# Two-block transformer with mixed attention, gated FFN and mixture of experts

A Trainium2 kernel in Tile, and a series of changes to it. Each change is traced through the code, then its result is given.

The kernel runs 256 tokens of width 1024 through two blocks: attention heads, output projection, gated FFN with a short convolution, then modulated attention and routed experts. Weights arrive by DMA as chunks; `split` turns each unit into a high and a low part in one of the three `WHL` buffers, and three matmuls per product accumulate in a PSUM bank. `turn_block` closes a projection, normalises the rows, transposes them and writes the next `h` pair, following a step string whose dots call a fill function. Every buffer and bank tag has one slot, so a new tile waits until every access to the old one is done. `pin` keeps chosen instructions in the order of the code; other ready work may move.

## The inputs

The reference program's inputs, by name, type and shape:

~~~text
x: float32 [1, 256, 1024]
attn_pre_g: float32 [1, 1024]
w_in: float32 [1, 1024, 2304]
swa_sinks: float32 [1, 8]
swa_out_g: float32 [1, 512]
diff_lq1: float32 [1, 64]
diff_lk1: float32 [1, 64]
diff_lq2: float32 [1, 64]
diff_lk2: float32 [1, 64]
diff_subln_g: float32 [1, 128]
w_out: float32 [1, 1024, 1024]
attn_post_g: float32 [1, 1024]
ffn_pre_g: float32 [1, 1024]
w_up: float32 [1, 1024, 8192]
conv_w: float32 [1, 3, 8192]
conv_b: float32 [1, 8192]
w_down: float32 [1, 4096, 1024]
ffn_post_g: float32 [1, 1024]
c_2: float32 [1, 1024]
w_ada_2: float32 [1, 1024, 6144]
b_ada_2: float32 [1, 6144]
g_mix_2: float32 [1, 1024]
w_in_2: float32 [1, 1024, 3072]
g_dil_out_2: float32 [1, 512]
g_sb_out_2: float32 [1, 512]
w_out_2: float32 [1, 1024, 1024]
g_ffn_2: float32 [1, 1024]
w_group_2: float32 [1, 1024, 4]
w_expert_2: float32 [1, 1024, 32]
w_gate_2: float32 [1, 32, 1024, 512]
w_up_2: float32 [1, 32, 1024, 512]
w_down_2: float32 [1, 32, 512, 1024]
g_final_2: float32 [1024]
~~~

## The kernel

This version passes the check below. Parts that the changes do not touch are left out, as marked.

~~~python
import math
from contextlib import ExitStack
import numpy as np
import concourse.bass as bass
import concourse.tile as tile
from concourse import mybir
F32 = mybir.dt.float32
F32R = mybir.dt.float32r
BF16 = mybir.dt.bfloat16
I32 = mybir.dt.int32
AF = mybir.ActivationFunctionType
ALU = mybir.AluOpType
AX = mybir.AxisListType
PSUM = bass.MemoryType.PSUM
D = 1024
S = 256
TB = 2
KT = 8
EPS = 1e-6
BIG = 1e30
RING = 10
H_H, H_L, QK_A, VO_A, QK_B, VO_B = range(10, 16)
WHL = (16, 17, 18)
MIX_A, ATT_P, ATT_S = 19, 20, 21
X = 22
AHEAD = len(WHL) - 1
LAG = 3
VEC = (2, 3, 6, 7, 8, 9, 4, 5)
def alibi_slopes(n):
    def pow2(m):
        start = 2.0 ** (-8.0 / m)
        return [start ** (i + 1) for i in range(m)]
# ... lines 33 to 58 left out
    def __init__(self, chunk, view, shape):
        self.chunk, self.view, self.shape = chunk, view, shape
        self.hl = None
        self.gate = None
class Chunk:
    def __init__(self, name, src):
        self.name, self.src = name, src
        self.left = 0
        self.tile = None
class AdaPart:
    def __init__(self, k, n, bank, pb, pin=True):
        self.k, self.n, self.bank, self.pb = k, n, bank, pb
        self.pin = k.pin if pin else lambda i: i
    def products(self):
        self.pa = self.k.bank(self.bank)
        for i, c in enumerate(self.k.ada_chunks[self.n]):
# ... lines 75 to 77 left out
            self.k.done(c)
    def copy(self, sp=None):
        pa = self.pa
        if sp is None:
# ... lines 82 to 84 left out
        self.pin(self.k.nc.scalar.activation(to, pa, AF.Copy))
    def sums(self):
        self.pin(self.k.mm(self.pb(), self.k.ones, self.sp, True, True))
class Kernel:
    def __init__(self, ctx, tc, a, out, stop=None):
        self.tc, self.nc, self.a, self.out, self.stop = tc, tc.nc, a, out, stop
        self.sb = ctx.enter_context(tc.tile_pool(name="sb", bufs=1))
        self.ps = ctx.enter_context(tc.tile_pool(name="ps", bufs=1, space=PSUM))
# ... lines 93 to 100 left out
    def t(self, shape, name, dtype=F32, bufs=1, tag=None):
        return self.sb.tile(shape, dtype, name=name, tag=tag or name, bufs=bufs)
    def buf(self, i, shape, dtype=F32):
        return self.sb.tile(list(shape), dtype, name=f"buf{i}", tag=f"buf{i}", bufs=1)
    def bank(self, i, shape=(128, 512)):
        return self.ps.tile(list(shape), F32, name=f"bank{i}", tag=f"bank{i}", bufs=1)
    def rbank(self, ids, shape=(128, 512)):
        k = tuple(ids)
        n = self.rot.get(k, 0)
        self.rot[k] = n + 1
        return self.bank(k[n % len(k)], shape)
    def add_chunk(self, name, src, views, shape):
        c = Chunk(name, src)
        self.chunks.append(c)
        c.left = len(views)
        return [Unit(c, v, shape) for v in views]
# ... lines 117 to 123 left out
    def give(self, *tags):
        self.free.extend(tags)
        self.pump()
    def done(self, chunk):
        chunk.left -= 1
        if not chunk.left:
            self.give(chunk.tag)
    def split(self, u, pin=lambda i: i, engine=None):
        nc = self.nc
        raw = u.view(u.chunk.tile)
        if self.next_split < 4:
            pin = self.pin
        if u.gate is not None:
            nc.gpsimd.tensor_tensor(raw, raw, u.gate(), op=ALU.mult)
        hl = self.buf(WHL[self.next_split % len(WHL)], [128, 2] + list(u.shape[1:]), F32R)
        H, L = hl[:, 0], hl[:, 1]
        pin(nc.scalar.activation(H, raw, AF.Copy))
        engine = engine or (nc.gpsimd if self.next_split < 2 else nc.vector)
        pin(engine.tensor_tensor(L, raw, H, op=ALU.subtract))
        u.hl = (H, L)
        self.done(u.chunk)
    def take(self, ahead=AHEAD):
        n = self.next_use
        while self.next_split < min(n + 1 + ahead, len(self.units)):
            u = self.units[self.next_split]
            if u.chunk.tile is None:
                assert self.next_split > n, u.chunk.name
                break
            self.split(u)
            self.next_split += 1
        self.next_use += 1
        return self.units[n].hl
    def ahead(self, pin=lambda i: i, engine=None):
        n = self.next_split
        if n < len(self.units) and n <= self.next_use + AHEAD and self.units[n].chunk.tile is not None:
            self.split(self.units[n], pin, engine)
            self.next_split += 1
    def mm(self, out, lhsT, rhs, start, stop):
        return self.nc.tensor.matmul(out, lhsT, rhs, start=start, stop=stop, skip_group_check=True)
    def tr(self, out, in_, ident):
        return self.nc.tensor.transpose(out, in_, ident)
    def pin(self, i):
        return self.tc.keep_in_program_order(i)
    def mm3(self, out, a, b, start, stop):
        self.mm(out, a[0], b[0], start, False)
        self.mm(out, a[0], b[1], False, False)
        self.mm(out, a[1], b[0], False, stop)
    def rstd(self, ss, n, width, out=None):
        nc = self.nc
        r = self.t([128, width], "rstd", bufs=4) if out is None else out
        nc.vector.tensor_scalar(r, ss, 1.0 / n, EPS, op0=ALU.mult, op1=ALU.add)
        nc.gpsimd.tensor_tensor(r, r, self.mhalf[:, :width], op=ALU.pow)
        return r
    def square_sum(self, src, acc, width):
        j = self.t([128, 512], "junk", BF16)
        self.nc.scalar.activation(j[:, :width], src, AF.Square, accum_out=acc)
    def row_rstd(self, halves, out=None, pin=lambda i: i):
        return self.root(self.squares(halves, pin), out)
    def squares(self, halves, pin):
        ss = self.t([128, 2], "ss2", bufs=2)
        j = self.t([128, 512], "junk", BF16)
        for hf in range(2):
            pin(self.nc.scalar.activation(j, halves[hf], AF.Square, scale=1.0 / 32, accum_out=ss[:, hf:hf + 1]))
        return ss
    def root(self, ss, out=None, pin=lambda i: i):
        r = self.t([128, 1], "rstd", bufs=4) if out is None else out
        pin(self.nc.vector.scalar_tensor_tensor(r, ss[:, 0:1], EPS, ss[:, 1:2], op0=ALU.add, op1=ALU.add))
        pin(self.nc.gpsimd.tensor_tensor(r, r, self.mhalf[:, :1], op=ALU.pow))
        return r
    def first_norm_T(self, x, gain, hH, hL):
        nc, pin = self.nc, self.pin
        xs = self.buf(ATT_P, [128, TB, D])
        tmp = self.buf(ATT_S, [128, 2, 2, 4, 128])
        r, pt = [], {}
        halves = [[x[:, tb, 0:512], x[:, tb, 512:1024]] for tb in range(TB)]
        ss = [self.squares(halves[tb], pin) for tb in range(TB)]
        for tb in range(TB):
            r.append(self.root(ss[tb], pin=pin))
            for hf in range(2):
                to = xs[:, tb, hf * 512:hf * 512 + 512]
                if tb and not hf:
                    pin(nc.scalar.activation(to, halves[tb][hf], AF.Copy, scale=r[tb]))
                else:
                    pin(nc.vector.tensor_scalar(to, halves[tb][hf], r[tb], None, op0=ALU.mult))
            for half in range(2):
                pt[half, tb] = self.bank(4 + 2 * half + tb, (128, 4, 128))
                xv = xs[:, tb, :].rearrange("t (p k) -> t k p", k=KT)
                for kk in range(4):
                    pin(self.tr(pt[half, tb][:, kk, :], xv[:, half * 4 + kk, :], self.ident))
        def gained(half, tb):
            ks = slice(half * 4, half * 4 + 4)
            pin(nc.vector.tensor_tensor(tmp[:, half, tb], pt[half, tb], gain[:, ks, None].to_broadcast([128, 4, 128]),
                                        op=ALU.mult))
        def high(half, tb):
            pin(nc.scalar.activation(hH[:, half * 4:half * 4 + 4, tb * 128:tb * 128 + 128], tmp[:, half, tb], AF.Copy))
        def low(half, tb):
            ks, ts = slice(half * 4, half * 4 + 4), slice(tb * 128, tb * 128 + 128)
            pin(nc.vector.tensor_tensor(hL[:, ks, ts], tmp[:, half, tb], hH[:, ks, ts], op=ALU.subtract))
        for what in 'w00 g00 h00 g10 h10 g01 h01 g11 h11 w00 l00 l01 l10 l11'.split():
            half, tb = int(what[1]), int(what[2])
            if what[0] == "w":
                self.ahead(pin)
            else:
                {"g": gained, "h": high, "l": low}[what[0]](half, tb)
    def by_k(self, acc, w, h, first):
        if first:
            for i, (n, m, ks) in enumerate(((0, 0, range(4)), (0, 0, range(4, 8)), (1, 0, range(8)), (0, 1, range(8)))):
                for k in ks:
                    self.mm(acc, w[n][:, k], h[m][:, k, :], i == 0 and k == 0, i == 3 and k == KT - 1)
        else:
            for k in range(KT):
                self.mm3(acc, (w[0][:, k], w[1][:, k]), (h[0][:, k, :], h[1][:, k, :]), k == 0, k == KT - 1)
    def proj_fm(self, h, out, banks, scale=1.0, first=False):
        w = self.take()
        acc = self.rbank(banks, (128, 256))
        self.by_k(acc, w, h, first)
        self.ahead()
        self.nc.scalar.activation(out, acc, AF.Copy, scale=scale)
    def proj_tm(self, h, out, bankpair):
        acc = [self.bank(b) for b in bankpair]
        for q in range(4):
            w = self.take()
            for kk in range(2):
                k = q * 2 + kk
                for tb in range(TB):
                    ts = slice(tb * 128, tb * 128 + 128)
                    self.mm3(acc[tb], (h[0][:, k, ts], h[1][:, k, ts]), (w[0][:, kk, :], w[1][:, kk, :]),
                             k == 0, k == KT - 1)
            if q == 3:
                for tb in range(TB):
                    self.nc.scalar.activation(out[:, tb, :], acc[tb], AF.Copy)
            yield
    def w_rows(self, src, c0, n=256):
        v = src.rearrange("(p k) c -> p k c", k=KT)[:, :, c0:c0 + n]
        def load(t):
            self.nc.sync.dma_start(t[:, :KT * n].rearrange("p (k c) -> p k c", k=KT), v)
        return load
    def w_part(self, src, c0, k0):
        v = src.rearrange("(p k) c -> p k c", k=KT)[:, k0:k0 + 4, c0:c0 + 512]
        def load(t):
            self.nc.sync.dma_start(t.rearrange("p (k c) -> p k c", k=4), v)
        return load
    def w_pair(self, src, k, part, pieces=1):
        n = src.shape[2] * k // 4
        v = src.rearrange("e (p k) c -> p e (k c)", k=k)[:, :, part * n:part * n + n]
        def load(t):
            t = t.rearrange("p (e c) -> p e c", e=2)
            for i in range(pieces):
                cs = slice(i * n // pieces, (i + 1) * n // pieces)
                self.nc.sync.dma_start(t[:, :, cs], v[:, :, cs])
        return load
    def w_tiles(self, src, r0):
        v = src[r0:r0 + 256, :].rearrange("(i p) c -> p i c", p=128)
        def load(t):
            self.nc.sync.dma_start(t.rearrange("p (i c) -> p i c", i=2), v)
        return load
    FM = [128, KT, 128]
    TM = [128, 2, 512]
    RW = [128, 1024]
    def fm_units(self, name, w, c0, n=2):
        views = [lambda t, j=j: t.rearrange("p (k c) -> p k c", k=KT)[:, :, j * 128:(j + 1) * 128] for j in range(n)]
        return self.add_chunk(name, self.w_rows(w, c0), views, self.FM)
    def first_units(self, name, w, c0):
        wv = w.rearrange("(p k) c -> p k c", k=KT)
        def load(t):
            for j in range(2):
                self.nc.sync.dma_start(t[:, j * 1024:(j + 1) * 1024].rearrange("p (k c) -> p k c", k=KT),
                                       wv[:, :, c0 + j * 128:c0 + (j + 1) * 128])
        views = [lambda t, j=j: t[:, j * 1024:(j + 1) * 1024].rearrange("p (k c) -> p k c", k=KT) for j in range(2)]
        return self.add_chunk(name, load, views, self.FM)
    def tm_units(self, name, w, c0):
# ... lines 295 to 298 left out
        return us
    def row_units(self, name, w, r0):
        views = [lambda t, j=j: t[:, j * 1024:(j + 1) * 1024] for j in range(2)]
        return self.add_chunk(name, self.w_tiles(w, r0), views, self.RW)
# ... lines 303 to 314 left out
    def add_raw(self, name, src):
        c = Chunk(name, src)
        c.left = 1
        self.chunks.append(c)
        return c
    def plan(self):
        a = self.a
        U = self.units
        self.ada_chunks = {}
        self.experts = {}
        def ada(*ns):
            for n in ns:
                self.ada_chunks[n] = [self.add_raw("ada", self.w_part(a["w_ada_2"][0], n * 512, k0)) for k0 in (0, 4)]
# ... lines 328 to 407 left out
    def col_gain(self, src, name):
        g = self.t([128, KT], name)
        self.nc.sync.dma_start(g, src.rearrange("(p k) -> p k", k=KT))
        return g
    def row_bcast(self, src, name, bufs=1, n=1024):
        g = self.t([128, n], name, bufs=bufs)
        self.nc.sync.dma_start(g, bass.AP(tensor=src.tensor, offset=src.offset, ap=[[0, 128], [1, n]]))
        return g
# ... lines 416 to 422 left out
    def scores(self, bank, q, k):
        sc = self.bank(bank, (128, 384))
        self.mm(sc[:, 0:128], q[:, 0:128], k[:, 0:128], True, True)
        self.mm(sc[:, 128:384], q[:, 128:256], k[:, 0:256], True, True)
        return sc
    def biased(self, sc, dist, slope):
        sb = self.room("s")
        self.nc.vector.scalar_tensor_tensor(sb, dist, -float(slope), sc, op0=ALU.mult, op1=ALU.add)
        return sb
    BLK = ((0, 128), (128, 384))
    def row_max(self, sb, negate):
        m = self.t([128, 2], "rowmax", bufs=4)
        for tb, (c0, c1) in enumerate(self.BLK):
            self.nc.vector.tensor_reduce(m[:, tb:tb + 1], sb[:, c0:c1], axis=AX.X, op=ALU.max, negate=negate)
        return m
# ... lines 438 to 445 left out
    def pv(self, o, pT, v):
        self.mm(o[0], pT[:, 0:128], v[0], True, True)
        self.mm(o[1], pT[:, 128:256], v[0], True, False)
        self.mm(o[1], pT[:, 256:384], v[1], False, True)
    def to_mix(self, o_sb, r, i0, n, gain, banks):
        nc = self.nc
        for tb in range(TB):
# ... lines 453 to 459 left out
            H, L = mix[:, 0, j0:j0 + n, ts], mix[:, 1, j0:j0 + n, ts]
# ... lines 461 to 468 left out
            nc.vector.tensor_tensor(L, tmp[:, :n], H, op=ALU.subtract)
    def half_out(self, o_sb, i0, gain, banks):
        ss = self.t([128, 2], "ss2", bufs=2)
        for tb in range(TB):
# ... lines 473 to 486 left out
    def h_tiles(self):
        return [self.buf(i, [128, KT, 256], F32R) for i in (H_H, H_L)]
    def att_tiles(self):
        p, w = self.buf(ATT_P, [128, 2048]), self.buf(ATT_S, [128, 2048])
        self.rooms = {"p": [p[:, i * 384:(i + 1) * 384] for i in range(4)],
                      "o": [p[:, 1536 + i * 256:1792 + i * 256].rearrange("p (b c) -> p b c", b=2) for i in range(2)],
                      "s": [w[:, i * 384:(i + 1) * 384] for i in range(2)],
                      "t": [w[:, 768 + i * 384:1152 + i * 384] for i in range(2)]}
        self.room_n = dict.fromkeys(self.rooms, 0)
    def room(self, k):
        n = self.room_n[k]
        self.room_n[k] = n + 1
        return self.rooms[k][n % len(self.rooms[k])]
    def score_pair(self, banks, qs, ks):
        sc = [self.bank(b, (128, 384)) for b in banks]
        for i in range(2):
# ... lines 503 to 505 left out
        return sc
    def swa(self, qa, ka, va, o_sb):
        nc = self.nc
        slopes = alibi_slopes(12)[:8]
# ... lines 510 to 526 left out
        def turn(j):
            for g in range(2):
                st[j + 4 * g] = self.probs_T(st[j + 4 * g], 4 + g)
        def pv(j):
            for g in range(2):
                h = j + 4 * g
                cs = slice(h * 64, h * 64 + 64)
                self.pv([o[0][:, cs], o[1][:, cs]], st.pop(h), [va[:, tb, g * 64:g * 64 + 64] for tb in range(TB)])
# ... lines 535 to 571 left out
        def turn(h):
            st[h] = self.probs_T(st[h], 4)
# ... lines 574 to 582 left out
        def out(h):
            ob, r = os.pop(h)
            self.to_mix([ob[:, 0, :], ob[:, 1, :]], [r[:, 0:1], r[:, 1:2]], 4 + h, 1, self.fg[:, 4:5], [4])
# ... lines 586 to 610 left out
    def turn_block(self, last, acc, gpost, gain, shift, h, fill, order, banks):
        nc, pin, x = self.nc, self.pin, self.x
        P, S = self.buf(ATT_P, [128, 4, 512]), self.buf(ATT_S, [128, 4, 4, 128])
        cs = [slice(hf * 512, hf * 512 + 512) for hf in range(2)]
        r = [None, None]
        ss = [None, None]
        def squares(src, tb, hf):
            if not hf:
                ss[tb] = self.t([128, 2], "ss2", bufs=2)
            j = self.t([128, 512], "junk", BF16)
            pin(nc.scalar.activation(j, src, AF.Square, scale=1.0 / 32, accum_out=ss[tb][:, hf:hf + 1]))
        def root(tb):
            r[tb] = self.t([128, 1], "rstd", bufs=4)
            pin(nc.vector.scalar_tensor_tensor(r[tb], ss[tb][:, 0:1], EPS, ss[tb][:, 1:2], op0=ALU.add, op1=ALU.add))
            pin(nc.gpsimd.tensor_tensor(r[tb], r[tb], self.mhalf[:, :1], op=ALU.pow))
        def gained(tb, hf):
            pin(nc.vector.tensor_tensor(P[:, 2 * tb + hf], acc[tb][hf], gpost[:, cs[hf]], op=ALU.mult))
        def added(tb, hf):
            xs = x[:, tb, cs[hf]]
            pin(nc.vector.scalar_tensor_tensor(xs, P[:, 2 * tb + hf], r[tb], xs, op0=ALU.mult, op1=ALU.add))
        def scaled(tb):
            pin(nc.vector.tensor_scalar(P[:, 2 * tb], x[:, tb, cs[0]], r[tb], None, op0=ALU.mult))
            if tb:
                pin(nc.scalar.activation(P[:, 2 * tb + 1], x[:, tb, cs[1]], AF.Copy, scale=r[tb]))
            else:
                pin(nc.vector.tensor_scalar(P[:, 2 * tb + 1], x[:, tb, cs[1]], r[tb], None, op0=ALU.mult))
        pt = {}
        def turned(tb):
            xv = P[:, 2 * tb:2 * tb + 2].rearrange("t h c -> t (h c)").rearrange("t (p k) -> t k p", k=KT)
            for half in range(2):
                pt[tb, half] = self.bank(banks[2 * tb + half], (128, 4, 128))
                for kk in range(4):
                    pin(self.tr(pt[tb, half][:, kk, :], xv[:, half * 4 + kk, :], self.ident))
        def modulated(tb, half):
            ks, t = slice(half * 4, half * 4 + 4), S[:, 2 * tb + half]
            pin(nc.vector.tensor_tensor(t, pt[tb, half], gain[:, ks, None].to_broadcast([128, 4, 128]), op=ALU.mult))
            if shift is not None:
                pin(nc.vector.tensor_tensor(t, t, shift[:, ks, None].to_broadcast([128, 4, 128]), op=ALU.add))
        def high(tb, half):
            ks = slice(half * 4, half * 4 + 4)
            pin(nc.scalar.activation(h[0][:, ks, tb * 128:tb * 128 + 128], S[:, 2 * tb + half], AF.Copy))
        def modulated_by_act(tb, half):
            ks, t = slice(half * 4, half * 4 + 4), S[:, 2 * tb + half]
            for i in range(4):
                k = half * 4 + i
                if shift is None:
                    pin(nc.scalar.activation(t[:, i], pt[tb, half][:, i], AF.Copy, scale=gain[:, k:k + 1]))
                else:
                    pin(nc.scalar.activation(t[:, i], pt[tb, half][:, i], AF.Identity, scale=gain[:, k:k + 1],
                                             bias=shift[:, k:k + 1]))
        def rest(tb, half):
            ks, ts = slice(half * 4, half * 4 + 4), slice(tb * 128, tb * 128 + 128)
            pin(nc.vector.tensor_tensor(h[1][:, ks, ts], S[:, 2 * tb + half], h[0][:, ks, ts], op=ALU.subtract))
        steps = {"p": last, "q": lambda tb, hf: squares(acc[tb][hf], tb, hf), "s": lambda tb, hf: squares(x[:, tb, cs[hf]], tb, hf),
                 "g": gained, "r": root, "a": added, "x": scaled, "t": turned, "h": high, "m": modulated, "n": modulated_by_act, "l": rest}
        for what in order.split():
            if what == ".":
                fill()
            else:
                steps[what[0]](*map(int, what[1:]))
    def block1(self):
        nc, a = self.nc, self.a
        h = self.h_tiles()
        s2 = self.buf(QK_A, [128, 2048])
        qa = s2[:, 0:1024].rearrange("p (j t) -> p j t", j=4)
        ka = s2[:, 1024:1280]
        vaT = s2[:, 1280:1536]
        va = s2[:, 1536:1792].rearrange("p (b c) -> p b c", b=2)
        o_sb = self.buf(VO_A, [128, 2, 512])
        qkb = self.buf(QK_B, [128, 8, 256])
        qb, kb = qkb[:, 0:4], qkb[:, 4:8]
        vb = self.buf(VO_B, [128, 2, 512])
        mixa = self.buf(MIX_A, [128, 2, 4, 256], F32R)
        self.first_norm_T(self.x, self.g_pre, h[0], h[1])
        self.att_tiles()
        self.proj_fm(h, ka, [0, 1], first=True)
        self.proj_fm(h, vaT, [0, 1], first=True)
        for j in range(4):
            self.proj_fm(h, qa[:, j, :], [0, 1], 0.125)
        pt = self.bank(4, (128, 2, 128))
        for tb in range(TB):
            self.tr(pt[:, tb, :], vaT[:, tb * 128:(tb + 1) * 128], self.ident)
        nc.vector.tensor_copy(va, pt)
        self.feature_rows()
        def qk():
            for j in range(4):
                self.proj_fm(h, qb[:, j, :], [0, 1], 0.125)
                yield
            for j in range(4):
                self.proj_fm(h, kb[:, j, :], [0, 1])
                yield
        self.mix = [mixa, None]
        self.cond()
        lp = self.t([128, 2], "lp")
        lj = self.t([128, 64], "lj", tag="diag", bufs=2)
# ... lines 706 to 711 left out
        nc.vector.tensor_scalar(self.nlam, self.nlam, -(0.8 - 0.6 * math.exp(0.0)), None, op0=ALU.add)
        interleave(self.swa(qa, ka, va, o_sb), qk(), [1, 1, 1, 0, 1, 1, 0, 1, 1, 0, 1, 0, 0])
        self.mix[1] = self.buf(QK_A, [128, 2, 4, 256], F32R)
        def rest():
            yield from self.proj_tm(h, vb, (0, 1))
            self.acc = [[self.bank(0), self.bank(1)], [self.bank(6), self.bank(7)]]
            yield from self.wout(0, 4, self.acc)
        interleave(self.diff(qb, kb, vb), rest(), [2, 1, 1, 0, 1, 0, 1, 0, 1, 0, 0, 1])
        self.conv_loads()
        for _ in self.wout(4, 6, self.acc):
            pass
    def conv_loads(self):
        nc, a = self.nc, self.a
        self.crow = self.buf(QK_B, [128, 2, 128])
        cw = a["conv_w"][0].rearrange("w (i p) -> (w i) p", p=128)
        nc.sync.dma_start(self.crow[:, 0, :], cw[0:128, :])
        nc.sync.dma_start(self.crow[0:64, 1, :], cw[128:192, :])
        nc.sync.dma_start(self.crow[64:128, 1, :], a["conv_b"][0].rearrange("(i p) -> i p", p=128))
        self.g_ffn1 = self.col_gain(a["ffn_pre_g"][0], "g_pre2")
    def conv_rows(self):
        cT = self.t([128, 256], "convT")
        pt = self.bank(5, (128, 2, 128))
        for i in range(2):
            self.tr(pt[:, i, :], self.crow[:, i, :], self.ident)
        self.nc.vector.tensor_copy(cT.rearrange("p (i c) -> p i c", i=2), pt)
        return cT
    ORDER = ("p0 q00 q01 p1 . g00 g01 r0 q10 q11 a00 s00 a01 s01 r1 g10 g11 a10 s10 r0 a11 s11 x0 t0 r1 . "
             "m00 x1 t1 h00 m01 h01 m10 h10 m11 h11 . l00 l01 l10 l11 .")
    ORDER2 = ("p0 q00 q01 p1 . g00 g01 r0 q10 q11 a00 s00 a01 s01 r1 g10 g11 a10 s10 r0 a11 s11 x0 t0 r1 . "
              "x1 t1 m00 h00 m01 n10 h10 h01 m11 h11 . l00 l10 l01 l11 .")
    def last_wout(self):
        w = [self.take(), self.take(AHEAD - 1)]
        def last(tb):
            ts = slice(tb * 128, tb * 128 + 128)
            for hf in range(2):
                cs = slice(hf * 512, hf * 512 + 512)
                for i in range(2):
                    self.mm3(self.acc[tb][hf], (self.mix[1][:, 0, 2 + i, ts], self.mix[1][:, 1, 2 + i, ts]),
                             (w[i][0][:, cs], w[i][1][:, cs]), False, i == 1)
        return last
    def fills(self, parts, steps, to=None):
        steps = steps.split("/")
        todo = {k: iter(parts) for k in "mc"}
        def fill():
            for k in steps.pop(0):
                if k in "sS":
                    self.ahead(self.pin, self.nc.gpsimd if k == "S" else self.nc.vector)
                else:
                    getattr(next(todo[k]), {"m": "products", "c": "copy"}[k])(*([to] if to is not None and k == "c" else []))
        return fill
    def ffn(self):
        nc, a = self.nc, self.a
        g_pre = self.g_ffn1
        h = self.h_tiles()
        parts = [AdaPart(self, n, 2 + n, None) for n in range(2)]
        sp = self.ada_pair()
        self.turn_block(self.last_wout(), self.acc, self.brow1, g_pre, None, h,
                        self.fills(parts, "mm/S/cc/s", sp),
                        self.ORDER, (4, 5, 0, 1))
        self.pin(nc.scalar.preload_act_table_set("gelu_apprx_tanh_and_others"))
        self.brow2 = self.row_bcast(a["ffn_post_g"][0], "brow", bufs=1)
        cT = self.conv_rows()
        acc = [[self.bank(0), self.bank(1)], [self.bank(2), self.bank(3)]]
        self.acc = acc
        conv = self.buf(ATT_P, [128, 2, 2, 256])
        gvs = self.buf(ATT_S, [128, 4, 2, 256], F32R)
        def up(i):
            u = self.bank(4 + i % 2, (128, 2, 256))
            c = conv[:, i % 2]
            for s in range(2):
                w = self.take()
                self.by_k(u[:, s, :], w, h, i + s == 0)
                if s == 0:
                    self.ahead()
            for s in range(2):
                n = s * 32 + i
                if s:
                    self.ahead()
                nc.scalar.activation(c[:, s, :], u[:, s, :], AF.Identity, scale=cT[:, 128 + n:129 + n],
                                     bias=cT[:, 192 + n:193 + n])
                nc.vector.scalar_tensor_tensor(c[:, s, 1:], u[:, s, 0:255], cT[:, 64 + n:65 + n], c[:, s, 1:],
                                               op0=ALU.mult, op1=ALU.add)
                nc.vector.scalar_tensor_tensor(c[:, s, 2:], u[:, s, 0:254], cT[:, n:n + 1], c[:, s, 2:],
                                               op0=ALU.mult, op1=ALU.add)
            nc.scalar.activation(c[:, 0, :], c[:, 0, :], AF.Gelu_apprx_tanh)
            nc.vector.tensor_tensor(c[:, 0, :], c[:, 0, :], c[:, 1, :], op=ALU.mult)
            g = gvs[:, i % 4]
            nc.scalar.activation(g[:, 0, :], c[:, 0, :], AF.Copy)
            nc.vector.tensor_tensor(g[:, 1, :], c[:, 0, :], g[:, 0, :], op=ALU.subtract)
            return g
        def down(i, g, w, tb, hfs=(0, 1)):
            ts = slice(tb * 128, tb * 128 + 128)
            for hf in hfs:
                cs = slice(hf * 512, hf * 512 + 512)
                self.mm3(acc[tb][hf], (g[:, 0, ts], g[:, 1, ts]), (w[0][:, cs], w[1][:, cs]), i == 0, i == 31)
# ... lines 807 to 809 left out
        for i in range(32):
            g.append(up(i))
            if i == 0:
                pb = self.bank(7, (128, KT))
                self.ada_sums(sp, pb)
                self.ada_col(0, pb, False)
            while done < (i - 4) * 8 * len(VEC) / 26:
                next(ada, None)
# ... lines 818 to 827 left out
        def last(tb):
            for hf in range(2):
                for i in range(2):
                    down(30 + i, g[30 + i], w[i], tb, (hf,))
        self.last_down = last
    def ada_pair(self):
        return self.t([128, KT, 128], "adap2", tag="gffn")
    def ada_sums(self, sp, pb):
        for k in range(KT):
            self.pin(self.mm(pb[:, k:k + 1], sp[:, k, :], self.ones[:, 0:1], True, True))
    def cond_loads(self):
        nc, a = self.nc, self.a
# ... lines 840 to 844 left out
        for i in range(5):
            nc.sync.dma_start(self.bcol[:, i, :], a["b_ada_2"][0, i * D:(i + 1) * D].rearrange("(p k) -> p k", k=KT))
        self.mod = self.t([128, 6, KT], "mod")
    def cond(self):
        nc = self.nc
        e = self.t([128, KT], "g_mix")
        self.pin(nc.scalar.activation(e, self.c, AF.Exp, scale=-1.0))
        nc.vector.tensor_scalar(e, e, 1.0, 32.0, op0=ALU.add, op1=ALU.mult)
        nc.vector.reciprocal(e, e)
# ... lines 854 to 856 left out
    def ada_steps(self, ns):
        nc = self.nc
        pb = self.bank(7, (128, 4, KT))
        late = []
        def sums():
            i, sp = late.pop()
            self.ada_sums(sp, pb[:, i - 1])
            self.ada_col(i, pb[:, i - 1], False)
        for n in ns:
            p = AdaPart(self, n, 6, None, False)
            p.pa = self.bank(6)
            if n % 2 == 0:
                sp = self.ada_pair()
            for i, c in enumerate(self.ada_chunks[n]):
                for g in range(4):
                    w, s = c.tile[:, g * 512:(g + 1) * 512], self.c[:, 4 * i + g:4 * i + g + 1]
                    if i + g:
                        nc.vector.scalar_tensor_tensor(p.pa, w, s, p.pa, op0=ALU.mult, op1=ALU.add)
                    else:
                        nc.vector.tensor_scalar(p.pa, w, s, None, op0=ALU.mult)
                    if g == 3:
                        self.done(c)
                    if (i, g) == (0, 3) and late:
                        sums()
                    if (i, g) == (1, 3):
                        p.copy(sp)
                    yield
            if n % 2:
                late.append((n // 2, sp))
        sums()
    def ada_col(self, i, pb, pin=True):
        i = self.nc.vector.tensor_tensor(self.mod[:, i, :], pb, self.bcol[:, i, :], op=ALU.add)
        if pin:
            self.pin(i)
    def ada_row(self, hf, out, pb):
        cs = slice(hf * 512, hf * 512 + 512)
        self.nc.vector.tensor_tensor(out[:, cs], pb, out[:, cs], op=ALU.add)
    def one_plus(self, i, src, name):
        g = self.col_gain(src, name)
        self.nc.vector.scalar_tensor_tensor(g, self.mod[:, i, :], 1.0, g, op0=ALU.add, op1=ALU.mult)
        return g
    def dil(self, q, k, v, o_sb):
        nc = self.nc
        slopes = np.array([2.0 ** (-8.0 * (i + 1) / 8) for i in range(8)], dtype=np.float32)
        dist, mult = self.dist2[:, 0:384], self.dist2[:, 384:768]
        st = {}
        den = self.t([128, 8, 2], "den")
        def qk(j):
            sc = self.score_pair((2, 3), [q[b:b + 64, j, :] for b in (0, 64)], [k[b:b + 64, j, :] for b in (0, 64)])
            for g in range(2):
# ... lines 907 to 909 left out
                p = self.room("p")
                for tb, (c0, c1) in enumerate(self.BLK):
                    nc.scalar.activation(p[:, c0:c1], sb[:, c0:c1], AF.Exp, bias=nm[:, tb:tb + 1])
                for tb, (c0, c1) in enumerate(self.BLK):
                    nc.vector.scalar_tensor_tensor(p[:, c0:c1], p[:, c0:c1], 1.0, mult[:, c0:c1], op0=ALU.mult,
                                                   op1=ALU.mult, accum_out=den[:, h, tb:tb + 1])
                st[h] = p
            nc.vector.reciprocal(den[:, 2 * j:2 * j + 2, :], den[:, 2 * j:2 * j + 2, :])
        def turn(j):
            for g in range(2):
                st[2 * j + g] = self.probs_T(st[2 * j + g], 4 + g)
# ... lines 921 to 933 left out
    def stick(self, q, k, v, sq, gain):
# ... lines 935 to 937 left out
        def diag(t):
            return t.rearrange("p (b c) -> p b c", b=3)[:, 0::2, :]
# ... lines 940 to 959 left out
        def turn(h):
            nk, lb = st[h]
            bt = self.bank(4, (128, 384))
            self.mm(bt[:, 0:256], self.after, nk[:, 0:256], True, False)
            self.mm(bt[:, 128:256], self.ones, nk[:, 256:384], False, True)
            self.mm(bt[:, 256:384], self.after, nk[:, 256:384], True, True)
            nc.vector.tensor_tensor(lb, lb, bt, op=ALU.subtract)
# ... lines 967 to 969 left out
        def pv(j):
            o = self.bank(5, (128, 256))
            for g in range(2):
# ... lines 973 to 975 left out
                w = st.pop(h)
                self.mm(og, v[:, 0, cs], w[:, 0:256], True, False)
                self.mm(og[:, 128:256], v[:, 1, cs], w[:, 256:384], False, True)
            H, L = self.mix[1][:, 0, j], self.mix[1][:, 1, j]
            nc.scalar.activation(H, o, AF.Copy, scale=gain[:, j:j + 1])
            nc.vector.scalar_tensor_tensor(L, o, gain[:, j:j + 1], H.bitcast(F32), op0=ALU.mult, op1=ALU.subtract)
            nc.scalar.activation(sq[:, j > 0], o, AF.Square)
            if j:
                nc.gpsimd.tensor_tensor(sq[:, 0], sq[:, 0], sq[:, 1], op=ALU.add)
        for step in range(4 + 2):
            if step >= 2:
# ... lines 987 to 989 left out
                turn(2 * step - 2)
                yield
                turn(2 * step - 1)
                yield
            if step < 4:
                qk(step)
                if step == 3:
                    self.give(QK_B)
                yield
        ss = self.bank(4, (128, 2))
        for tb in range(TB):
            self.mm(ss[:, tb:tb + 1], sq[:, 0, tb * 128:tb * 128 + 128], self.ones[:, 0:1], True, True)
        self.r_sb = self.rstd(ss, 512, 2)
    def block2(self):
        nc, a = self.nc, self.a
        self.dist2 = self.t([128, 768], "dist", BF16)
        nc.gpsimd.dma_start(self.dist2, a["k_dist2"])
        gain = self.one_plus(1, a["g_mix_2"][0], "g_mix")
        self.gate_ffn = self.row_bcast(a["b_ada_2"][0, 5 * D:6 * D], "gffn")
        h = self.h_tiles()
        self.mix = [self.buf(MIX_A, [128, 2, 4, 256], F32R), None]
        self.att_tiles()
        def carve(i, j):
            qk, vo = self.buf(i, [128, 8, 256]), self.buf(j, [128, 4, 512])
            return qk[:, 0:4], qk[:, 4:8], vo[:, 0:2], vo[:, 2:4]
        qd, kd, vd, od = carve(QK_A, VO_A)
        qs, ks, vs, room = carve(QK_B, VO_B)
        room = room.rearrange("p b c -> p (b c)")
        pr = {}
        parts = [AdaPart(self, n, (6, 7)[n % 2], lambda n=n: pr[n]) for n in (11, 10)]
        self.turn_block(self.last_down, self.acc, self.brow2, gain, self.mod[:, 0, :], h,
                        self.fills(parts, "mm/S/cc/s"),
                        self.ORDER2, (4, 5, 2, 3))
        self.gate_mix = self.t([128, D], "brow")
        for j in range(4):
            self.proj_fm(h, qd[:, j, :], [0, 1], 0.125, j == 0)
            if 1 <= j <= 2:
                pr[9 + j] = self.bank(1 + j)
                parts[2 - j].sums()
                self.ada_row(j - 1, self.gate_ffn, pr[9 + j])
        for j in range(4):
            self.proj_fm(h, kd[:, j, :], [0, 1])
        for _ in self.proj_tm(h, vd, (0, 1)):
            pass
        def qk():
            for j in range(4):
                self.proj_fm(h, qs[:, j, :], [0, 1], 0.125)
                yield
            for j in range(4):
                self.proj_fm(h, ks[:, j, :], [0, 1])
                yield
        self.tc.keep_in_program_order(nc.scalar.preload_act_table_set("natural_log_exp_and_others"))
        interleave(self.dil(qd, kd, vd, od), qk(), [1, 1, 1, 0, 1, 1, 0, 1, 1, 0, 1, 0, 0])
        self.mix[1] = self.buf(QK_A, [128, 2, 4, 256], F32R)
        p = self.buf(ATT_P, [128, 2048])
# ... lines 1045 to 1047 left out
        self.give(VO_A, ATT_S)
        def rest():
            yield from self.proj_tm(h, vs, (0, 1))
            self.give(H_H, H_L)
            for hf in range(2):
                ks = slice(hf * 4, hf * 4 + 4)
                dg = self.t([128, 4, 128], "tmp", bufs=2)
                nc.vector.tensor_tensor(dg, self.ident[:, None, :].to_broadcast([128, 4, 128]),
                                        self.mod[:, 2, ks, None].to_broadcast([128, 4, 128]), op=ALU.mult)
                pr = self.bank(hf, (128, 4, 128))
                yield
                self.mm(pr, self.ones, dg, True, True)
                nc.scalar.activation(self.gate_mix.rearrange("t (p k) -> t k p", k=KT)[:, ks, :], pr, AF.Copy)
                yield
            self.route_weights()
# ... lines 1063 to 1070 left out
            yield from self.wout(4, 8, self.acc, 4)
        interleave(self.stick(qs, ks, vs, sq, self.fg[:, 9:13]), rest(), [1, 1, 1, 1, 1, 1, 1, 1, 1, 1, 1, 1, 1, 1, 2, 1])
        self.give(ATT_P)
    def gated_add(self, acc, gate):
# ... lines 1075 to 1099 left out
    def route(self, tb, xT, r):
# ... lines 1101 to 1104 left out
        L = self.t([128, 5, 8], "logits", bufs=2)
# ... lines 1106 to 1260 left out
    def moe(self):
        nc, a = self.nc, self.a
        A, B = self.A, self.mod[:, 3, :]
# ... lines 1264 to 1296 left out
        where = {pr: (i % 2, j * 128) for i, g in enumerate(groups) for j, pr in enumerate(g)}
        def selects(pr, tb, pin=lambda i: i):
            s = self.t([128, 128], "sel", tag="diag", bufs=2)
            sel[tb] = s
# ... lines 1301 to 1305 left out
        def row(pr, g, tb, k, start):
            return self.mm(g[k // 4][:, k % 4, :], x[tb][:, k, :], sel[tb], start, tb == 1)
# ... lines 1308 to 1312 left out
        def modulate(k, g, n):
            nc.scalar.activation(xt[:, k, :n], g, AF.Identity, scale=A[:, k:k + 1], bias=B[:, k:k + 1])
        def places(group):
            n = 2 * len(group)
            for tb in range(TB):
                nc.vector.tensor_tensor(hot[:, where[group[0]][0], tb, :64 * n].rearrange("p (e c) -> p e c", e=n),
                                        self.iota1[:, None, :].to_broadcast([128, n, 64]),
                                        self.rk[:, tb, 2 * group[0]:2 * group[0] + n, None].to_broadcast([128, n, 64]),
                                        op=ALU.is_equal)
        def gather(group, banks):
            n = 128 * len(group)
            each = 512 // n
# ... lines 1325 to 1359 left out
        def gated(g, u):
            act = self.t([128, 512], "act", tag="tmp", bufs=2)
            nc.scalar.activation(act, g, AF.Silu)
            nc.vector.tensor_tensor(act, act, u, op=ALU.mult)
            return act
        def act_T(pr, act, b):
# ... lines 1366 to 1372 left out
            return aT
        def down(pr, aT, banks):
            ps = [self.bank(b) for b in banks]
            for i in range(4):
# ... lines 1377 to 1385 left out
        def combine(pr, hf, last):
            for tb in range(TB):
                for part in range(2):
                    self.mm(acc[tb][hf], ST[pr][:, tb, :], y[hf][:, part], False, last and part == 1)
        def residual(tb, hf):
            self.pin(self.mm(acc[tb][hf], self.ident, self.x[:, tb, hf * 512:hf * 512 + 512], True, False))
        self.logits = []
        route = [self.route(tb, xT, r2[:, tb:tb + 1]) for tb in range(TB)]
        g = [self.bank(6 + half, (128, 4, 128)) for half in range(2)]
        def steps(tb, n):
            for _ in range(n):
                next(route[tb])
        def first_rows(tb, ks):
            for k in ks:
                self.pin(row(0, g, tb, k, tb == 0 and k % 4 == 0))
# ... lines 1401 to 1468 left out
    def dump(self):
        for tb in range(TB):
            self.nc.sync.dma_start(self.out[0, tb * 128:(tb + 1) * 128, :], self.x[:, tb, :])
# ... lines 1472 to 1488 left out
_INS = ['x', 'attn_pre_g', 'w_in', 'swa_sinks', 'swa_out_g', 'diff_lq1', 'diff_lk1', 'diff_lq2', 'diff_lk2',
# ... lines 1490 to 1492 left out
def build_nc(inputs, stop=None):
# ... lines 1494 to 1496 left out
    def add(name, arr):
        arrays[f"in_{name}_dram"] = arr
        aps[name] = nc.dram_tensor(f"in_{name}_dram", arr.shape, mybir.dt.from_np(arr.dtype), kind="ExternalInput").ap()
# ... lines 1500 to 1503 left out
    out = nc.dram_tensor("out_0_dram", (1, S, D), F32, kind="ExternalOutput").ap()
# ... lines 1505 to 1507 left out
def kernel(**inputs):
    from concourse.bass_utils import run_bass_kernel_spmd as _run
    nc, arrays = build_nc(inputs)
    r = _run(nc, [arrays], core_ids=[0])
    return r.results[0]["out_0_dram"]
~~~

## The check

Each version is built for the chip and then run in the instruction-level simulator with its race detector on. The run must end, and the outputs must be finite and agree with the reference within bounds. A version can fail by a data race (a PSUM bank conflict among them), a semaphore race, a deadlock, NaN or inf, wrong values, a read of memory that it has not written, or a refusal by the build. The simulator fills memory that was never written with NaN and refuses most reads of bytes that still belong to an earlier tile. Tile gives a tile its slot at its first write; tiles of one tag take their slots in the order in which the code first writes them, while other ready work may be reordered; a deadlock over slots is found when the kernel is built.

## Change 1, to the kernel above

~~~diff
--- before.py
+++ after.py
@@ -227,13 +227,14 @@
                 {"g": gained, "h": high, "l": low}[what[0]](half, tb)
     def by_k(self, acc, w, h, first):
         if first:
-            for i, (n, m, ks) in enumerate(((0, 0, range(4)), (0, 0, range(4, 8)), (1, 0, range(8)), (0, 1, range(8)))):
+            rest = ((1, 0, range(8)), (0, 1, range(8)))
+            for i, (n, m, ks) in enumerate(((0, 0, range(4)), (0, 0, range(4, 8))) + (rest if first == 1 else rest[::-1])):
                 for k in ks:
                     self.mm(acc, w[n][:, k], h[m][:, k, :], i == 0 and k == 0, i == 3 and k == KT - 1)
         else:
             for k in range(KT):
                 self.mm3(acc, (w[0][:, k], w[1][:, k]), (h[0][:, k, :], h[1][:, k, :]), k == 0, k == KT - 1)
-    def proj_fm(self, h, out, banks, scale=1.0, first=False):
+    def proj_fm(self, h, out, banks, scale=1.0, first=0):
         w = self.take()
         acc = self.rbank(banks, (128, 256))
         self.by_k(acc, w, h, first)
@@ -683,8 +684,8 @@
         mixa = self.buf(MIX_A, [128, 2, 4, 256], F32R)
         self.first_norm_T(self.x, self.g_pre, h[0], h[1])
         self.att_tiles()
-        self.proj_fm(h, ka, [0, 1], first=True)
-        self.proj_fm(h, vaT, [0, 1], first=True)
+        self.proj_fm(h, ka, [0, 1], first=1)
+        self.proj_fm(h, vaT, [0, 1], first=1)
         for j in range(4):
             self.proj_fm(h, qa[:, j, :], [0, 1], 0.125)
         pt = self.bank(4, (128, 2, 128))
@@ -730,15 +731,15 @@
         self.g_ffn1 = self.col_gain(a["ffn_pre_g"][0], "g_pre2")
     def conv_rows(self):
         cT = self.t([128, 256], "convT")
-        pt = self.bank(5, (128, 2, 128))
+        pt = self.bank(7, (128, 2, 128))
         for i in range(2):
-            self.tr(pt[:, i, :], self.crow[:, i, :], self.ident)
+            self.pin(self.tr(pt[:, i, :], self.crow[:, i, :], self.ident))
         self.nc.vector.tensor_copy(cT.rearrange("p (i c) -> p i c", i=2), pt)
         return cT
-    ORDER = ("p0 q00 q01 p1 . g00 g01 r0 q10 q11 a00 s00 a01 s01 r1 g10 g11 a10 s10 r0 a11 s11 x0 t0 r1 . "
-             "m00 x1 t1 h00 m01 h01 m10 h10 m11 h11 . l00 l01 l10 l11 .")
-    ORDER2 = ("p0 q00 q01 p1 . g00 g01 r0 q10 q11 a00 s00 a01 s01 r1 g10 g11 a10 s10 r0 a11 s11 x0 t0 r1 . "
-              "x1 t1 m00 h00 m01 n10 h10 h01 m11 h11 . l00 l10 l01 l11 .")
+    ORDER = ("p0 q00 q01 p1 g00 g01 . r0 q10 q11 a00 s00 a01 s01 r1 g10 g11 . a10 s10 r0 a11 s11 x0 t0 r1 "
+             "m00 x1 t1 h00 m01 h01 m10 h10 m11 h11 l00 l01 l10 l11 .")
+    ORDER2 = ("p0 q00 q01 p1 g00 g01 . r0 q10 q11 a00 s00 a01 s01 r1 g10 g11 . a10 s10 r0 a11 s11 x0 t0 r1 "
+              "x1 t1 m00 h00 m01 n10 h10 h01 m11 h11 l00 l10 l01 l11 .")
     def last_wout(self):
         w = [self.take(), self.take(AHEAD - 1)]
         def last(tb):
@@ -749,13 +750,17 @@
                     self.mm3(self.acc[tb][hf], (self.mix[1][:, 0, 2 + i, ts], self.mix[1][:, 1, 2 + i, ts]),
                              (w[i][0][:, cs], w[i][1][:, cs]), False, i == 1)
         return last
-    def fills(self, parts, steps, to=None):
+    def fills(self, parts, steps, spare, left, to=None):
         steps = steps.split("/")
         todo = {k: iter(parts) for k in "mc"}
         def fill():
             for k in steps.pop(0):
-                if k in "sS":
-                    self.ahead(self.pin, self.nc.gpsimd if k == "S" else self.nc.vector)
+                if k == "s":
+                    self.ahead(self.pin, self.nc.vector)
+                elif k == "z":
+                    left()
+                elif k == "w":
+                    self.pin(self.mm(self.bank(spare), self.ident, self.base, True, True))
                 else:
                     getattr(next(todo[k]), {"m": "products", "c": "copy"}[k])(*([to] if to is not None and k == "c" else []))
         return fill
@@ -765,12 +770,13 @@
         h = self.h_tiles()
         parts = [AdaPart(self, n, 2 + n, None) for n in range(2)]
         sp = self.ada_pair()
+        conv = []
         self.turn_block(self.last_wout(), self.acc, self.brow1, g_pre, None, h,
-                        self.fills(parts, "mm/S/cc/s", sp),
+                        self.fills(parts, "mm/zww/sccs", 1, lambda: conv.append(self.conv_rows()), sp),
                         self.ORDER, (4, 5, 0, 1))
         self.pin(nc.scalar.preload_act_table_set("gelu_apprx_tanh_and_others"))
         self.brow2 = self.row_bcast(a["ffn_post_g"][0], "brow", bufs=1)
-        cT = self.conv_rows()
+        cT = conv[0]
         acc = [[self.bank(0), self.bank(1)], [self.bank(2), self.bank(3)]]
         self.acc = acc
         conv = self.buf(ATT_P, [128, 2, 2, 256])
@@ -780,7 +786,7 @@
             c = conv[:, i % 2]
             for s in range(2):
                 w = self.take()
-                self.by_k(u[:, s, :], w, h, i + s == 0)
+                self.by_k(u[:, s, :], w, h, 0 if i else 1 + s)
                 if s == 0:
                     self.ahead()
             for s in range(2):
@@ -883,7 +889,7 @@
                     yield
             if n % 2:
                 late.append((n // 2, sp))
-        sums()
+        self.last_sums = sums
     def ada_col(self, i, pb, pin=True):
         i = self.nc.vector.tensor_tensor(self.mod[:, i, :], pb, self.bcol[:, i, :], op=ALU.add)
         if pin:
@@ -1005,7 +1011,6 @@
         self.dist2 = self.t([128, 768], "dist", BF16)
         nc.gpsimd.dma_start(self.dist2, a["k_dist2"])
         gain = self.one_plus(1, a["g_mix_2"][0], "g_mix")
-        self.gate_ffn = self.row_bcast(a["b_ada_2"][0, 5 * D:6 * D], "gffn")
         h = self.h_tiles()
         self.mix = [self.buf(MIX_A, [128, 2, 4, 256], F32R), None]
         self.att_tiles()
@@ -1016,13 +1021,14 @@
         qs, ks, vs, room = carve(QK_B, VO_B)
         room = room.rearrange("p b c -> p (b c)")
         pr = {}
-        parts = [AdaPart(self, n, (6, 7)[n % 2], lambda n=n: pr[n]) for n in (11, 10)]
+        parts = [AdaPart(self, n, (1, 6)[n % 2], lambda n=n: pr[n]) for n in (11, 10)]
         self.turn_block(self.last_down, self.acc, self.brow2, gain, self.mod[:, 0, :], h,
-                        self.fills(parts, "mm/S/cc/s"),
+                        self.fills(parts, "mm/zw/sccs", 0, self.last_sums),
                         self.ORDER2, (4, 5, 2, 3))
+        self.gate_ffn = self.row_bcast(a["b_ada_2"][0, 5 * D:6 * D], "gffn")
         self.gate_mix = self.t([128, D], "brow")
         for j in range(4):
-            self.proj_fm(h, qd[:, j, :], [0, 1], 0.125, j == 0)
+            self.proj_fm(h, qd[:, j, :], [0, 1], 0.125, 1 + (j == 1) if j < 2 else 0)
             if 1 <= j <= 2:
                 pr[9 + j] = self.bank(1 + j)
                 parts[2 - j].sums()
~~~

The change regroups the fills of both `turn_block` orders, moves `conv_rows` and the last `ada_steps` sums into them, adds spare matmuls, and varies the `by_k` order. Two things are to be checked: whether `self.last_sums` reads its `gffn` pair before `gate_ffn` takes that slot, and whether banks 0, 1 and 7 are rewritten only after the `self.acc` reads of them.

`VEC` ends with 4 and 5, so `late` ends holding `(2, sp)`, with `sp` under the one-slot tag `gffn`. The resume that ran `sums()` now stores it. The `z` of `"mm/zw/sccs"` calls it at the second dot of `ORDER2`: eight matmuls read `sp[:, k, :]`, and `ada_col` writes `self.mod[:, 2, :]`. The line `self.gate_ffn = self.row_bcast(` now stands after that `turn_block` call, so its DMA is a later first write and gets the slot once those reads are done. `rest` reads `self.mod[:, 2, ks, None]` later still.

In `ffn`, `self.acc` lies on banks 0, 1, 6 and 7. The bank 7 transposes come at the second dot, behind `q11` and `g11`; the two `w` matmuls on bank 1 stand behind `q01` and `g01`. In `block2`, `self.acc` lies on banks 0 to 3. Part 10 writes bank 1 at the first dot, behind `g01`; `w` writes bank 0 behind `g00`; part 11 has moved to bank 6 and leaves bank 7 to the sums. Each pinned writer follows the readers it waits for.

Verdict: it passes the check.

Result: the version passed the check.

## Change 2, to the kernel above

~~~diff
--- before.py
+++ after.py
@@ -883,7 +883,7 @@
                     yield
             if n % 2:
                 late.append((n // 2, sp))
-        sums()
+        self.last_sums = sums
     def ada_col(self, i, pb, pin=True):
         i = self.nc.vector.tensor_tensor(self.mod[:, i, :], pb, self.bcol[:, i, :], op=ALU.add)
         if pin:
~~~

The change stores the closing `sums` of `ada_steps` in `self.last_sums` where the generator used to call it. Two things are to be checked: whether the last pair of `VEC` still reaches `self.mod[:, 2, :]` before `rest` in `block2` reads it, and whether the `sp` tile under tag `gffn` has had all its uses when `gate_ffn` takes that slot.

`VEC` forms the pairs (2, 3), (6, 7), (8, 9) and (4, 5), and `late` receives 1, 3, 4 and 2 in turn. The test `if (i, g) == (0, 3) and late` pops an entry while the following pair's first chunk is worked on, so 1, 3 and 4 are popped at n = 6, 8 and 4. No pair follows (4, 5); only the closing `sums()` popped `(2, sp)`. `last_sums` is a name that this diff brings in, and the diff adds no call of it. The eight matmuls and the `ada_col` with `i` = 2 are therefore never issued, and `self.mod[:, 2, :]`, 8 floats per partition, stays unwritten. In `rest`, the multiplication into `dg` takes `self.mod[:, 2, ks, None]`, which has no producer to wait for.

The `sp` tile of that pair is last touched by `p.copy(sp)` at n = 5. That is earlier code, so `gate_ffn` gets the one `gffn` slot and nothing blocks there.

The build succeeds, and the run stops at the read of `mod` bytes that were never written.

Verdict: it reads memory that it has not written, or goes out of bounds.

Result: the version read memory that it had not written, or went out of bounds.

~~~text
RuntimeError: Attempt to read data for sbuf tensor mod_108 (id: 21) accessed memory that's uninitialized
~~~

## Change 3, on top of change 1

~~~diff
--- before.py
+++ after.py
@@ -736,9 +736,9 @@
             self.pin(self.tr(pt[:, i, :], self.crow[:, i, :], self.ident))
         self.nc.vector.tensor_copy(cT.rearrange("p (i c) -> p i c", i=2), pt)
         return cT
-    ORDER = ("p0 q00 q01 p1 g00 g01 . r0 q10 q11 a00 s00 a01 s01 r1 g10 g11 . a10 s10 r0 a11 s11 x0 t0 r1 "
+    ORDER = ("p0 q00 q01 p1 . g00 g01 r0 q10 q11 a00 s00 a01 s01 r1 g10 g11 a10 s10 r0 a11 s11 x0 t0 r1 "
              "m00 x1 t1 h00 m01 h01 m10 h10 m11 h11 l00 l01 l10 l11 .")
-    ORDER2 = ("p0 q00 q01 p1 g00 g01 . r0 q10 q11 a00 s00 a01 s01 r1 g10 g11 . a10 s10 r0 a11 s11 x0 t0 r1 "
+    ORDER2 = ("p0 q00 q01 p1 . g00 g01 r0 q10 q11 a00 s00 a01 s01 r1 g10 g11 a10 s10 r0 a11 s11 x0 t0 r1 "
               "x1 t1 m00 h00 m01 n10 h10 h01 m11 h11 l00 l10 l01 l11 .")
     def last_wout(self):
         w = [self.take(), self.take(AHEAD - 1)]
@@ -772,7 +772,7 @@
         sp = self.ada_pair()
         conv = []
         self.turn_block(self.last_wout(), self.acc, self.brow1, g_pre, None, h,
-                        self.fills(parts, "mm/zww/sccs", 1, lambda: conv.append(self.conv_rows()), sp),
+                        self.fills(parts, "mmzww/sccs", 1, lambda: conv.append(self.conv_rows()), sp),
                         self.ORDER, (4, 5, 0, 1))
         self.pin(nc.scalar.preload_act_table_set("gelu_apprx_tanh_and_others"))
         self.brow2 = self.row_bcast(a["ffn_post_g"][0], "brow", bufs=1)
@@ -1023,7 +1023,7 @@
         pr = {}
         parts = [AdaPart(self, n, (1, 6)[n % 2], lambda n=n: pr[n]) for n in (11, 10)]
         self.turn_block(self.last_down, self.acc, self.brow2, gain, self.mod[:, 0, :], h,
-                        self.fills(parts, "mm/zw/sccs", 0, self.last_sums),
+                        self.fills(parts, "mmzw/sccs", 0, self.last_sums),
                         self.ORDER2, (4, 5, 2, 3))
         self.gate_ffn = self.row_bcast(a["b_ada_2"][0, 5 * D:6 * D], "gffn")
         self.gate_mix = self.t([128, D], "brow")
~~~

The change moves the first dot of `ORDER` and `ORDER2` to just after `p1`, drops the middle dot, and merges the first two fill steps. Two things are to be checked: whether the bank 7 transposes of `conv_rows` can wait for `q11` and `g11` without blocking them, and whether the bank 1 products in `block2` likewise wait for `q01` and `g01`.

`block1` puts `self.acc[1][1]` on bank 7, a tag with one slot, freed only after every access, `q11` and `g11` included. `ORDER` now begins `p0 q00 q01 p1 . g00`, and its first step is `mmzww`. After the products on banks 2 and 3, `z` calls `conv_rows`, whose `self.pin(self.tr(` on bank 7 precedes `q11` and `g11` in the code. Those two are pinned as well, and `pin` is `keep_in_program_order`.

The circle is short. The first transpose needs bank 7, and its one slot of one is held by `self.acc[1][1]`. That slot comes back after `q11` and `g11`. `g11` must stay behind the transposes, through the `tensor_copy` in `conv_rows` that reads them and stands ahead of the pinned `g00`. `g10` stays behind them too, so bank 6 is never freed and `p.pa = self.bank(6)` in `ada_steps` waits with it.

In `block2`, `mmzw` writes part 10's products to bank 1 ahead of `g01`, which still reads `self.acc[0][1]`: a second circle. The `ffn` block comes earlier in the code, so bank 7 is met first, and the build ends in a deadlock over slots.

Verdict: it deadlocks.

Result: the version deadlocked.

~~~text
DeadlockException: Deadlock detected!
Tile wr_5279 (needed by I-5280, InstMemset from kernel.py::1093) is waiting for a slot of tag 'dist' of pool 'sb' (bufs=1); all of that tag's slots are held by dist_4158.
Tile buf18_1405 (needed by I-1406, InstActivation from kernel.py::140) is waiting for a slot of tag 'buf18' (without tag= or offset=, a tile's tag is its name) of pool 'sb' (bufs=1); all of that tag's slots are held by buf18_1221.
Tile bank7_1282 (needed by I-1283, InstMatmult from kernel.py::164) is waiting for a slot of tag 'bank7' (without tag= or offset=, a tile's tag is its name) of pool 'ps' (bufs=1); all of that tag's slots are held by bank7_988.
[cut]
~~~
